# A change to a kernel

A Trainium2 kernel in Tile. Each change is traced through the code before it is run; then its result is given, and at the end why.

## The inputs

From the reference program:

~~~python
D_MODEL = 1024
BATCH = 1
SEQ = 256
DEPTH = 1
GLA_HEADS = 4
GLA_DK = 128
GLA_DV = 256
GLA_RANK = 16
GLA_TAU = 16.0
GLA_CHUNK = 64
GLA_QK = GLA_HEADS * GLA_DK
GLA_V = GLA_HEADS * GLA_DV
SGU_GROUPS = 8
SGU_CH = D_MODEL // SGU_GROUPS
SGU_W = SGU_GROUPS * SGU_CH
SGU_CHUNK = 128
PEER_HEADS = 8
PEER_NKEYS = 128
PEER_NEXP = PEER_NKEYS * PEER_NKEYS
PEER_DQ = 256
PEER_TOPK = 16
PEER_BLOCK = 128
EPS = 1e-6
IN_SIZES = (GLA_QK, GLA_QK, GLA_V, GLA_V, GLA_RANK, SGU_W, SGU_W, D_MODEL, D_MODEL)
IN_WIDTH = sum(IN_SIZES)
IN_SPLITS = [int(s) for s in np.cumsum(IN_SIZES)[:-1]]
DEPTH_2 = 2
GRID_W = 64
CTX_LEN = 256
ROPE_THETA = 10000.0
Q_BLOCK = 128
MLA_HEADS = 4
MLA_Q_RANK = 256
MLA_KV_RANK = 128
MLA_NOPE = 64
MLA_ROPE = 32
MLA_V = 64
DIFF_HEADS = 4
DIFF_QK = 32
DIFF_V = 2 * DIFF_QK
GQA_HEADS = 8
GQA_KV_HEADS = 2
GQA_DIM = 64
GQA_GROUP = GQA_HEADS // GQA_KV_HEADS
MIX_WIDTH = MLA_HEADS * MLA_V + DIFF_HEADS * DIFF_V + GQA_HEADS * GQA_DIM
def setup_inputs(seed=0):
    out = dict(first_inputs(seed))
    for name, value in second_inputs(seed + 1).items():
        if name != "x":
            out[name + "_2"] = value
    return out
def setup_inputs(seed=0):
    import zlib
    import numpy as np
    out = dict(_drawn_inputs(seed))
    spreads = {}
    factors = {'b_ada': 4.124,
     'norm1_w': 8.0,
     'w_alpha_up': 2.741,
     'b_alpha': 8.0,
     'gla_norm_w': 8.0,
     'sgu_ln_w': 8.0,
     'sgu_ln_b': 8.0,
     'sgu_b': 8.0,
     'norm2_w': 8.0,
     'peer_w_q': 8.0,
     'peer_keys1': 8.0,
     'peer_keys2': 8.0,
     'peer_down': 8.0,
     'peer_up': 8.0,
     'final_norm_w': 2.899,
     'g_attn_pre_2': 2.919,
     'g_mla_q_2': 8.0,
     'g_mla_kv_2': 6.572,
     'lambda_q2_2': 4.18,
     'lambda_k2_2': 7.059,
     'g_diff_sub_2': 24.616,
     'g_gqa_q_2': 8.0,
     'g_gqa_k_2': 8.0,
     'g_ffn_post_2': 2.893,
     'g_attn_post_2': 4.615,
     'lambda_q1_2': 8.0,
     'lambda_k1_2': 8.0}
    for name, (base, spread) in spreads.items():
        noise = np.random.default_rng([zlib.crc32(name.encode()), seed]).standard_normal(out[name].shape)
        drawn = base * np.exp(spread * noise) if base else spread * noise
        out[name] = __import__('jax').numpy.asarray(drawn.astype(out[name].dtype))
    for name, factor in factors.items():
        out[name] = (out[name] * factor).astype(out[name].dtype)
    return out
~~~

## The kernel

This version passes the check below. Parts that the changes do not touch are left out, as marked.

~~~python
import math
from contextlib import ExitStack
import numpy as np
import concourse.bass as bass
import concourse.tile as tile
from concourse import mybir
from concourse._compat import with_exitstack
F32 = mybir.dt.float32
F32R = mybir.dt.float32r
I32 = mybir.dt.int32
BF16 = mybir.dt.bfloat16
U32 = mybir.dt.uint32
# ... lines 13 to 16 left out
P = 128
T = 256
D = 1024
KD = 8
EPS = 1e-6
FFN = 2816
U = 1024
NFT = FFN // 128
MLA_SCALE = 1.0 / math.sqrt(96)
DIFF_SCALE = 1.0 / math.sqrt(32)
GQA_SCALE = 1.0 / math.sqrt(64)
# ... lines 28 to 37 left out
               ("apre", 16), ("apost", 16), ("fpre", 16), ("fpost", 16), ("sgu_b", 8)])
_layout(ROWS, [("gla", 1024), ("lnw", 1024), ("lnb", 1024), ("fin", 1024)]
        + [(f"{n}{l}", w) for l in range(2) for n, w in
           (("mq", 256), ("mkv", 128), ("dsub", 64), ("gq", 64), ("gk", 64),
            ("lq1", 32), ("lk1", 32), ("lq2", 32), ("lk2", 32))])
_layout(CST, [("ident", 128), ("tri", 128), ("iota", 16),
              ("cs", 64), ("ss", 64), ("cl", 128), ("sl", 128)])
def drain(g):
    for _ in g:
        pass
def merge(*gens):
    live = [[0.0, i, g] for i, g in enumerate(gens)]
    while live:
        e = min(live)
        try:
# ... lines 53 to 58 stand in the diff
def chain(*gens):
    for g in gens:
        yield from g
class Kern:
    def __init__(self, ctx, tc, a):
        self.tc, self.nc, self.a, self.ctx = tc, tc.nc, a, ctx
        self.dbg = a.get("_dbg")
    def dump(self, name, ap):
        if self.dbg is not None and name in self.dbg:
            self.nc.sync.dma_start(out=self.dbg[name], in_=ap)
    def dump2(self, name, ts):
        if self.dbg is not None and name in self.dbg:
            for t in range(2):
                self.nc.sync.dma_start(out=self.dbg[name][:, t, :], in_=ts[t])
    def pool(self, ctx, name, bufs=1, **kw):
        p = ctx.enter_context(self.tc.tile_pool(name=name, bufs=bufs, **kw))
        if DBG_POOLS is not None:
            DBG_POOLS.append((name, p))
        return p
    def setup(self):
        nc, a = self.nc, self.a
        self.per = self.pool(self.ctx, "per")
        self.small = self.pool(self.ctx, "small", 4)
        self.raw = self.pool(self.ctx, "raw", 4)
        self.rowp = self.pool(self.ctx, "rowp", 2)
        self.ps = self.pool(self.ctx, "ps", 4, space=PSUM)
        self.acc = self.pool(self.ctx, "acc", 4, space=PSUM)
        per = self.per
        self.xt = per.tile([P, 2, D], F32, name="xt")
        self.cvec = per.tile([P, KD, 3], F32, name="cvec")
# ... lines 89 to 91 left out
        for t in range(2):
            nc.sync.dma_start(out=self.xt[:, t, :], in_=a["x"][t * P:(t + 1) * P, :])
# ... lines 94 to 98 left out
        th = self.small.tile([P, KD, 3], F32, tag="cv", name="cvt")
        self.sil = per.tile([P, KD, 3], F32, name="sil")
        nc.scalar.activation(th, self.cvec, AF.Tanh, scale=0.5)
        nc.vector.scalar_tensor_tensor(self.sil, th, 1.0, self.cvec, op0=ALU.add, op1=ALU.mult)
        self.lhs1 = per.tile([P, KD, 32], F32, name="lhs1")
        self.lhs2 = per.tile([P, KD, 32], F32, name="lhs2")
# ... lines 105 to 119 left out
    def load(self, src, n=U):
        t = self.raw.tile([P, U], F32, tag="raw", name="raw")
        self.nc.sync.dma_start(out=t[:, :n], in_=src)
        return t
    def weight(self, src, n, split):
        nc = self.nc
        raw = self.load(src, n)
# ... lines 127 to 139 left out
    def sl(op, f):
# ... lines 141 to 145 left out
    def pst(self, shape, name="ps"):
        return self._ps(self.ps, shape, "ps", name)
# ... lines 148 to 158 left out
    def act_acc(self, name="acc"):
        return self.acc.tile([P, 512], F32, tag="acc", name=name)
    def ada_group(self, w, g, lhs, nv, mod, bias):
        nc = self.nc
        ps = self.pst([P, 512], "ada")
# ... lines 164 to 217 left out
    def operand(self, pool, shape, tag, split, bufs=None):
        kw = {} if bufs is None else {"bufs": bufs}
        if split:
            return (pool.tile(shape, F32R, tag=tag + "h", name=tag + "h", **kw),
                    pool.tile(shape, F32R, tag=tag + "l", name=tag + "l", **kw))
        return (pool.tile(shape, F32, tag=tag, name=tag, **kw),)
    def put(self, op, f, src, scale=1.0):
        nc = self.nc
        if scale == 1.0:
            nc.scalar.copy(f(op[0]), src)
        else:
            nc.scalar.activation(f(op[0]), src, AF.Copy, scale=scale)
        if len(op) == 2:
            if scale == 1.0:
                nc.vector.tensor_sub(f(op[1]), src, f(op[0]).bitcast(F32))
            else:
                nc.vector.scalar_tensor_tensor(f(op[1]), src, scale, f(op[0]).bitcast(F32),
                                               op0=ALU.mult, op1=ALU.subtract)
    def norm_T(self, x, s_col, b_col, op, name):
# ... lines 237 to 244 left out
        for kp in range(4):
# ... lines 246 to 250 left out
            for q in range(2):
                k = 2 * kp + q
                nc.scalar.activation(op[0][:, k, :], ps[:, q, :], AF.Identity,
                                     scale=s_col[:, k:k + 1], bias=b_col[:, k:k + 1])
                if len(op) == 2:
                    tmp = self.scratch()[:, :T]
# ... lines 257 to 260 left out
    def tok_T(self, xtok, op, scale=1.0):
# ... lines 262 to 270 left out
    def tok_block(self, op, src, N, split, pool=None, tag=None):
        pss = [self._ps(self.ps if pool is None else pool, [P, N], "ps" if tag is None else tag, f"blk{t}") for t in range(2)]
        nu = 4
        for u in range(nu):
            w = self.weight(src[u], 2 * N, split)
            wv = self.sl(w, lambda z: z[:, :2 * N].rearrange("p (k n) -> p k n", k=2))
            for t in range(2):
                for k in range(2):
                    kk = u * 2 + k
                    self.mm(pss[t], self.pairs(self.sl(op, lambda z: z[:, kk, t * P:(t + 1) * P]),
                                               self.sl(wv, lambda z: z[:, k, :])),
                            kk == 0, kk == KD - 1)
            yield (2.6 if split else 3.4) * N / 512
        self.blk = pss
    def block1(self):
        nc, a = self.nc, self.a
        with ExitStack() as cs:
            self.hilo = self.pool(cs, "hiloA", 3)
            A = self.pool(cs, "A", 17)
            self.scratch = lambda: A.tile([P, D], F32, tag="b4", name="scr")
            self.h2 = self.peer.tile([P, 2, D], F32, name="h2")
            drain(self.ada_group(a["w_ada"], 0, self.lhs1, 1, self.mod1, self.col("b_ada")))
# ... lines 293 to 295 left out
            hT = self.operand(A, [P, KD, T], "hT", True, bufs=1)
            drain(self.norm_T(self.xt, s1, m[:, 0:8], hT, "n1"))
# ... lines 298 to 305 left out
            drain(self.tok_T(lambda t: self.mg[t], mT, 0.5))
            for b in range(2):
                drain(self.tok_block(mT, a["w1b"][12 + b], 512, True))
                for t in range(2):
                    sl = slice(b * 512, (b + 1) * 512)
                    tmp = self.scratch()[:, :512]
# ... lines 312 to 320 left out
    def proj1(self, A, hT):
        nc, a = self.nc, self.a
        w1 = a["w1b"]
        split = True
# ... lines 325 to 342 left out
        ps = self.pst([P, T], "alr")
# ... lines 344 to 397 left out
        for b in range(2):
            blk = yield from block(b)
# ... lines 400 to 403 left out
        for b in range(2):
            blk = yield from block(2 + b)
# ... lines 406 to 412 left out
        for b in range(2):
            blk = yield from block(4 + b)
# ... lines 415 to 417 left out
        for b in range(2):
            blk = yield from block(6 + b)
# ... lines 420 to 422 left out
        for b in range(2):
            blk = yield from block(8 + b)
            for t in range(2):
                th = self.scratch()[:, :512]
                nc.scalar.activation(th, blk[t], AF.Tanh, scale=0.5)
                sl = slice(b * 512, (b + 1) * 512)
                nc.vector.scalar_tensor_tensor(o[t][:, sl], th, 1.0, o[t][:, sl], op0=ALU.add, op1=ALU.mult)
        for b in range(2):
            blk = yield from block(10 + b)
            for t in range(2):
                th = self.scratch()[:, :512]
                nc.scalar.activation(th, blk[t], AF.Tanh, scale=0.5)
                sl = slice(b * 512, (b + 1) * 512)
# ... lines 436 to 529 left out
    def topk(self, A):
        nc, a = self.nc, self.a
        hT = self.operand(A, [P, KD, T], "hT", True)
# ... lines 533 to 537 left out
        self.slots = []
        for h in range(8):
# ... lines 540 to 548 left out
            for t in range(2):
# ... lines 550 to 552 left out
                sc = A.tile([P, 2, P], F32, tag="sc", name="sc", bufs=4)
# ... lines 554 to 595 left out
        nc.vector.tensor_tensor(oh, oh, vif.unsqueeze(2).to_broadcast([P, 2, 16, 16]), op=ALU.mult)
# ... lines 597 to 652 left out
    def layer_consts(self, W, l):
# ... lines 654 to 664 left out
        pr = self.small.tile([P, 2, 32], F32, tag="lpr", name="lpr", bufs=1)
        for i in range(2):
            nc.vector.tensor_mul(pr[:, i, :], d[f"lq{i + 1}"], d[f"lk{i + 1}"])
        nc.vector.reduce_sum(lam, pr, axis=AX.X)
# ... lines 669 to 684 left out
    def w4(W, n):
        return W.tile([P, 1024], F32, tag="w4", name="w4", bufs=7)[:, :n]
    def rope(self, dst, src, H, hd, key, W):
        nc = self.nc
        half = hd // 2
        cs = self.c("cs" if key == "s" else "cl").rearrange("p (t d) -> p t d", t=2)
        sn = self.c("ss" if key == "s" else "sl").rearrange("p (t d) -> p t d", t=2)
        t2 = self.w4(W, 1024).rearrange("p (t d) -> p t d", t=2)[:, :, :H * hd].rearrange("p t (h d) -> p t h d", h=H)
        for t in range(2):
            nc.vector.tensor_tensor(t2[:, t, :, 0:half], src[:, t, :, half:hd],
                                    sn[:, t, 0:half].unsqueeze(1).to_broadcast([P, H, half]), op=ALU.mult)
            nc.vector.tensor_tensor(t2[:, t, :, half:hd], src[:, t, :, 0:half],
                                    sn[:, t, half:hd].unsqueeze(1).to_broadcast([P, H, half]), op=ALU.mult)
            nc.vector.tensor_tensor(src[:, t], src[:, t], cs[:, t, :].unsqueeze(1).to_broadcast([P, H, hd]), op=ALU.mult)
            for d, f in dst(t):
                nc.vector.tensor_tensor(d, f(src[:, t]), f(t2[:, t]), op=ALU.add)
    def transposed(self, srcs, rows):
        ps = self.pst([rows, len(srcs), P], "tr")
        for i, s in enumerate(srcs):
            self.nc.tensor.transpose(ps[:, i, :], s, self.ident)
        return ps
    def lowrank(self, W, src, n, g, tag):
        nc = self.nc
        ss = self.small.tile([P, 2], F32, tag="ss", name="ss")
        cn = self.w4(W, 512).rearrange("p (t d) -> p t d", t=2)
        for t in range(2):
            junk = self.rowp.tile([P, D], BF16, tag="junk", name="junk", bufs=1)
            nc.scalar.activation(junk[:, :n], src[:, t, :], AF.Square, accum_out=ss[:, t:t + 1])
        r = self.rstd(ss, 2, n, tag)
        for t in range(2):
            nc.vector.scalar_tensor_tensor(cn[:, t, :n], src[:, t, :], r[:, t:t + 1], g, op0=ALU.mult, op1=ALU.mult)
        nf = n // P
        ct = self.w4(W, 512).rearrange("p (t d) -> p t d", t=2)
        ps = self.pst([P, nf, 2, P], "lr")
        for f in range(nf):
            for t in range(2):
                nc.tensor.transpose(ps[:, f, t, :], cn[:, t, f * P:(f + 1) * P], self.ident)
        nc.scalar.copy(ct[:, :nf, :], ps.rearrange("p f t c -> p f (t c)"))
        return ct
    def gqa_norm(self, W, src, H, g, tag):
        nc = self.nc
        sq = self.w4(W, 1024).rearrange("p (t d) -> p t d", t=2)[:, :, :H * 64].rearrange("p t (h d) -> p t h d", h=H)
        rr = self.small.tile([P, 2 * H], F32, tag=f"rr{H}", name="rr", bufs=2)
        rv = rr.rearrange("p (t h) -> p t h", t=2)
        for t in range(2):
            nc.scalar.activation(sq[:, t], src[:, t], AF.Square)
            nc.vector.reduce_sum(rv[:, t, :], sq[:, t], axis=AX.X)
        self.rstd(rr, 2 * H, 64, tag)
        for t in range(2):
            nc.vector.tensor_tensor(src[:, t], src[:, t], g.unsqueeze(1).to_broadcast([P, H, 64]), op=ALU.mult)
            nc.vector.tensor_tensor(src[:, t], src[:, t], rv[:, t, :].unsqueeze(2).to_broadcast([P, H, 64]), op=ALU.mult)
    def stack(self, W, src, order):
        nc = self.nc
        s = self.w4(W, 768).rearrange("p (h x d) -> p h x d", h=8, x=3)
        sr = s.bitcast(F32R)
        i = order.index("h")
        for x, o in enumerate(order):
            if o == "h":
# ... lines 743 to 859 stand in the diff
        for i, kT in enumerate(keys):
# ... lines 861 to 877 stand in the diff
        for j in range(2 * nk):
            nc.tensor.transpose(ps[:, j, :], pr[:, j * P:(j + 1) * P], self.ident)
        if eng:
            nc.scalar.copy(PT[:, :2 * nk, qt * P:(qt + 1) * P], ps)
        else:
            nc.vector.tensor_copy(PT[:, :2 * nk, qt * P:(qt + 1) * P], ps)
    def attn_diff(self, st, l, W, kvs, dd):
        nc, d = self.nc, st["d"]
        qdS = self.q["qdS"]
        nk = len(kvs)
        for h in range(4):
            PT = self.w4(W, 1024).rearrange("p (j q) -> p j q", j=4)
            rec = []
            for qt in range(2):
                qs = slice(qt * P, (qt + 1) * P)
                (p0, s0), (p1, s1) = [self.softmax(W, (qdS[:, 2 * h + s, qs],), [(k["kdS"][:, 2 * h + s, :],) for k in kvs], nk)
                                      for s in range(2)]
                c = self.small.tile([P, 2], F32, tag="nls", name="nls", bufs=6)
                nc.vector.reciprocal(c[:, 0:1], s1)
                nc.vector.scalar_tensor_tensor(c[:, 0:1], c[:, 0:1], s0, d["nlam"], op0=ALU.mult, op1=ALU.mult)
                nc.vector.reciprocal(c[:, 1:2], s0)
                nc.vector.scalar_tensor_tensor(p0, p1, c[:, 0:1], p0, op0=ALU.mult, op1=ALU.add)
                rec.append(c[:, 1:2])
                self.probT(p0, PT, qt, nk, True)
                yield 2.0
            po = self.pst([P, 2, 64], "pd")
            for qt in range(2):
                for j in range(2 * nk):
                    kv = kvs[j // 2]
                    nc.tensor.matmul(po[:, qt, :], PT[:, j, qt * P:(qt + 1) * P],
                                     kv["kB"][:, j % 2, h * 64:(h + 1) * 64], start=j == 0, stop=j == 2 * nk - 1)
                nc.vector.tensor_scalar(dd[:, qt, h, :], po[:, qt, :], rec[qt], None, op0=ALU.mult)
            yield 1.5
    def attn_pair(self, st, W, yT, tile_i, qf, kf, vf, kvs):
        nc = self.nc
        nk = len(kvs)
        PTs = []
        for i in range(2):
            PT = self.w4(W, 1024).rearrange("p (j q) -> p j q", j=4)
            PTs.append(PT)
            for qt in range(2):
                qs = slice(qt * P, (qt + 1) * P)
                pr, s = self.softmax(W, self.sl(qf(i), lambda z: z[:, qs]), [kf(k, i) for k in kvs], nk)
                r = self.small.tile([P, 1], F32, tag="rs", name="rs", bufs=6)
                nc.vector.reciprocal(r, s)
                self.scale_rows(pr, r, st, 2 * i + qt)
                self.probT(pr, PT, qt, nk, qt == 0)
                yield 2.0
        po = self.pst([P, T], "po")
        for j in range(2 * nk):
            for i in range(2):
                nc.tensor.matmul(po[64 * i:64 * i + 64, :], vf(kvs[j // 2], j % 2, i), PTs[i][:, j, :],
# ... lines 930 to 939 stand in the diff
        sqf = sq.rearrange("p t (h d) -> p t h d", h=4)
        for t in range(2):
            nc.scalar.activation(sqf[:, t], dd[:, t], AF.Square)
            nc.vector.reduce_sum(ss[:, 4 * t:4 * t + 4], sqf[:, t], axis=AX.X)
        self.rstd(ss, 8, 64, f"ds{l}")
        nc.vector.tensor_tensor(ddf, ddf, ss.unsqueeze(2).to_broadcast([P, 8, 64]), op=ALU.mult)
        nc.vector.tensor_tensor(ddf, ddf, d["dsub"].unsqueeze(1).to_broadcast([P, 8, 64]), op=ALU.mult)
        ps = self.pst([P, 2, 2, P], "ddT")
        for f in range(2):
            for t in range(2):
                nc.tensor.transpose(ps[:, f, t, :], dd[:, t, 2 * f:2 * f + 2, :].rearrange("p h d -> p (h d)"), self.ident)
        self.put(yT, lambda z: z[:, 2:4, :], ps.rearrange("p f t c -> p f (t c)"))
        qmT, qgT = self.q["qmT"], self.q["qgT"]
        for hp in range(2):
            yield from self.attn_pair(
                st, W, yT, hp, lambda i: self.sl(qmT, lambda z: z[:, 2 * hp + i, :]),
                lambda k, i: self.sl(k["kmT"], lambda z: z[:, 2 * hp + i, :]),
                lambda k, kt, i: k["vm"][:, kt, 2 * hp + i, :], kvs)
        for hp in range(4):
            g = hp // 2
            rw = slice(64 * g, 64 * g + 64)
            yield from self.attn_pair(
                st, W, yT, 4 + hp, lambda i: self.sl(qgT, lambda z: z[rw, (2 * hp + i) % 4, :]),
                lambda k, i: self.sl(k["kgT"], lambda z: z[rw, 0, :]),
                lambda k, kt, i: k["kB"][:, kt, 384 + 64 * g:384 + 64 * g + 64], kvs)
# ... lines 965 to 983 stand in the diff
        x = st["x"]
# ... lines 985 to 1006 stand in the diff
            yield from self.tok_block(yT, a["w2o"][l, b], 512, split, self.acc, "acc")
            for t in range(2):
                banks[t][b] = self.blk[t]
        self.post(x, banks, gv, "pa")
        self.dump(f"{st['n']}a{l}", x)
        yield 3.0
        fT = self.operand(W, [P, KD, T], "bT", split)
        yield from self.norm_T(x, cc[:, 2, :], m[:, 24:32], fT, "f")
        gv = self.bcast_row(self.scratch(), cc[:, 3, :])
        banks = [[self.act_acc(f"f{t}{b}") for b in range(2)] for t in range(2)]
        with ExitStack() as fs:
            F = self.pool(fs, f"F{st['n']}{l}")
            outer = self.hilo
            if split:
                self.hilo = self.pool(fs, f"hiloF{l}", 5)
            for ft in range(NFT):
                ps = self.pst([P, 2, T], "gu")
                for g in range(2):
                    w = self.weight(a["wgu"][l, ft, g], U, split)
                    wv = self.sl(w, lambda z: z.rearrange("p (k n) -> p k n", k=8))
                    for k in range(KD):
                        self.mm(ps[:, g, :], self.pairs(self.sl(wv, lambda z: z[:, k, :]),
                                                        self.sl(fT, lambda z: z[:, k, :])), k == 0, k == KD - 1)
                th = F.tile([P, T], F32, tag="fth", name="fth", bufs=2)
                nc.scalar.activation(th, ps[:, 0, :], AF.Tanh, scale=0.5)
                nc.vector.scalar_tensor_tensor(th, th, 1.0, ps[:, 0, :], op0=ALU.add, op1=ALU.mult)
                hid = self.operand(F, [P, T], "hid", split, bufs=3)
                if split:
                    h32 = F.tile([P, T], F32, tag="h32", name="h32", bufs=2)
                    nc.vector.scalar_tensor_tensor(h32, th, 0.5, ps[:, 1, :], op0=ALU.mult, op1=ALU.mult)
                    nc.scalar.copy(hid[0], h32)
# ... lines 1038 to 1040 left out
                yield 5.1 if split else 6.8
                wd = self.weight(a["wd"][l, ft], U, split)
                for t in range(2):
                    for b in range(2):
                        self.mm(banks[t][b], self.pairs(self.sl(hid, lambda z: z[:, t * P:(t + 1) * P]),
                                                        self.sl(wd, lambda z: z[:, b * 512:(b + 1) * 512])),
                                ft == 0, ft == NFT - 1)
                yield 2.6 if split else 3.4
            self.hilo = outer
        self.post(x, banks, gv, "pf")
        self.dump(f"{st['n']}{l}", x)
        yield 3.0
    def run(self):
        nc, a = self.nc, self.a
        self.setup()
        self.b2 = self.pool(self.ctx, "b2")
        def ada2(l):
            return chain(*[self.ada_group(a["w_ada2"][l], g, self.lhs2, 2, self.mod2[l], self.col("b_ada2", 48 * l, 48))
                           for g in range(3)])
        with ExitStack() as cs:
            self.peer = self.pool(cs, "peer")
            self.block1()
            self.ring = self.pool(cs, "ring", 7)
            self.dot = self.ring.tile([P, 2, P], F32, name="dot", bufs=1)
            with ExitStack() as ts:
                self.hilo = self.pool(ts, "hiloT", 3)
# ... lines 1067 to 1095 stand in the diff
def body(ctx, tc, a):
    Kern(ctx, tc, a).run()
def _rope_tables():
    f = np.float32
    t = np.arange(T)
    row, col = (t // 64).astype(f), (t % 64).astype(f)
    out = []
    for rot in (32, 64):
        q = rot // 4
        inv = (f(10000.0) ** (-np.arange(q, dtype=f) / f(q))).astype(f)
        ang = np.concatenate([row[:, None] * inv, col[:, None] * inv], axis=1).astype(f)
        c, s = np.cos(ang).astype(f), np.sin(ang).astype(f)
        for z in (np.concatenate([c, c], 1), np.concatenate([-s, s], 1)):
            out.append(z.reshape(2, P, rot).transpose(1, 0, 2).reshape(P, 2 * rot))
    return out
def _constants():
# ... lines 1112 to 1114 left out
    same = (i[:, None] // 64) == (i[None, :] // 64)
# ... lines 1116 to 1118 left out
    msk = np.stack([low & same, low], 1).astype(np.int32)
# ... lines 1120 to 1122 left out
def _units(w):
    p = _pk(w)
    return np.stack([p[:, 2 * u:2 * u + 2].reshape(P, -1) for u in range(4)])
def _col(v):
    return v.reshape(-1, P).T
def _layout_inputs(i):
# ... lines 1129 to 1132 left out
    r["cvec"] = np.stack([_col(i["c"][0]), _col(i["c_2"][0]), _col(i["c_ctx_2"])], 2)
# ... lines 1134 to 1161 left out
    for l in range(2):
        w = i["w_in_2"][l]
        q_a, ckv, dq, dk, dv, gq, gk, gv = (w[:, s:e] for s, e in (
# ... lines 1165 to 1196 left out
~~~

## The check

Each version is built for the chip and then run in the instruction-level simulator with its race detector on. The run must end, and the outputs must be finite and agree with the reference within bounds. A version can fail by a data race, a semaphore race, a deadlock, NaN or inf, wrong values, a read of memory that it has not written, or a refusal by the build. The simulator fills memory that was never written with NaN and refuses most reads of bytes that still belong to an earlier tile. Tile gives a tile its slot at its first write; tiles of one tag take their slots in the order in which the code first writes them, while other ready work may be reordered; a deadlock over slots is found when the kernel is built. The race detector takes semaphore waits and drains, with what follows from them, as order. Queue order serves between TensorE's matmuls and transposes, except in the row-tile case below; on another engine it does not order a compute instruction's write after an earlier compute instruction's read, whatever the distance. It also counts as data races, when nothing orders them, two engines on one PSUM bank and 32-partition quadrant, reads included; two matmuls from different row tiles of one tiling mode into one bank and quadrant; and two Pool instructions in which different Q7 cores both read or both write the same 16 partitions, the cores being counted from each operand's start partition. A wait on an engine's compute instruction covers its earlier compute instructions. Most reads of SBUF or PSUM bytes last written under another tensor's name are refused, padding included.

## Change 1, to the kernel above

~~~diff
--- before.py
+++ after.py
@@ -53,6 +53,18 @@
             e[0] += next(e[2])
         except StopIteration:
             live.remove(e)
+def together(*gens):
+    live = [[0.0, i, g] for i, g in enumerate(gens)]
+    now = 0.0
+    while live:
+        e = min(live)
+        if e[0] > now:
+            yield e[0] - now
+            now = e[0]
+        try:
+            e[0] += next(e[2])
+        except StopIteration:
+            live.remove(e)
 def slow(g, f):
     for y in g:
         yield y * f
@@ -743,117 +755,144 @@
                 nc.scalar.copy(sr[:, :, x, :], src)
         nc.vector.tensor_sub(sr[:, :, order.index("l"), :], src, s[:, :, i, :])
         return s
-    def kv_tok(self, st, l, W, K, op):
-        nc, a, d = self.nc, self.a, st["d"]
+    def project(self, op, src, N, split, dst):
+        yield from self.tok_block(op, src, N, split, self.acc, "acc")
+        dst.append(self.blk)
+    def keys_diff(self, st, K, kA, kd, n):
+        nc = self.nc
+        if st["rope"]:
+            self.rope(lambda t: [(kd[:, t], lambda z: z)], kd, 8, 32, "s", self.W)
+            yield 1.0
+        kdS = K.tile([96, 8, T], F32R, tag=f"kdS{n}", name=f"kdS{n}")
+        for t in range(2):
+            yield from self.stack_T(kd[:, t], "hlh", kdS, t)
+        return kdS
+    def stack_T(self, src, order, dst, t):
+        s = self.stack(self.W, src, order)
+        yield 0.6
+        for b in range(2):
+            ps = self.transposed([s[:, 4 * b + i].rearrange("p x d -> p (x d)") for i in range(4)], 96)
+            self.nc.scalar.copy(dst[:, 4 * b:4 * b + 4, t * P:(t + 1) * P], ps)
+        yield 1.0
+    def kv_gen(self, st, l, K, op, proj):
+        nc, a, d, W = self.nc, self.a, st["d"], self.W
+        split, rope, n = st["split"], st["rope"], st["n"]
+        kv = st[f"kv{l}"] = {}
+        kA = K.tile([P, 2, 160], F32, tag="kA", name="kA", bufs=1)
+        kd = self.w4(W, 512).rearrange("p (t h d) -> p t h d", t=2, h=8)
+        kB = kv["kB"] = K.tile([P, 2, 512], F32, tag=f"kB{n}", name=f"kB{n}")
+        vm = kv["vm"] = K.tile([P, 2, 4, 64], F32, tag=f"vm{n}", name=f"vm{n}")
+        yield from self.tok_block(op, a["w2a"][l], 416, split, self.acc, "acc")
+        for t in range(2):
+            nc.scalar.copy(kd[:, t], self.blk[t][:, 160:416].rearrange("p (h d) -> p h d", h=8))
+            nc.scalar.copy(kA[:, t, :], self.blk[t][:, 0:160])
+        def diff():
+            kv["kdS"] = yield from self.keys_diff(st, K, kA, kd, n)
+        yield from together(proj[0], diff())
+        def mla():
+            ct = self.lowrank(W, kA[:, :, 0:128], 128, d["mkv"], f"kv{l}")
+            wkvb = self.load(a["wkvb"][l], 512)[:, :512]
+            yield 2.0
+            km = self.w4(W, 768).rearrange("p (t h d) -> p t h d", t=2, h=4)
+            for t in range(2):
+                ps = self.pst([P, 512], "kvb")
+                nc.tensor.matmul(ps, ct[:, 0, t * P:(t + 1) * P], wkvb, start=True, stop=True)
+                pv = ps.rearrange("p (h x d) -> p h x d", h=4, x=2)
+                nc.scalar.copy(km[:, t, :, 0:64], pv[:, :, 0, :])
+                nc.scalar.copy(vm[:, t, :, :], pv[:, :, 1, :])
+            kpe = kA[:, :, 128:160].unsqueeze(2)
+            if rope:
+                self.rope(lambda t: [(kpe[:, t], lambda z: z)], kpe, 1, 32, "s", W)
+            for t in range(2):
+                nc.vector.tensor_copy(km[:, t, :, 64:96], kpe[:, t].to_broadcast([P, 4, 32]))
+            yield 2.0
+            kv["kmT"] = kmT = self.operand(K, [96, 4, T], f"kmT{n}", True)
+            for t in range(2):
+                self.put(kmT, lambda z: z[:, :, t * P:(t + 1) * P],
+                         self.transposed([km[:, t, h, :] for h in range(4)], 96))
+            yield 1.5
+        def gqa():
+            gk = kB[:, :, 256:384].rearrange("p t (h d) -> p t h d", h=2)
+            self.gqa_norm(W, gk, 2, d["gk"], f"gk{l}")
+            yield 1.0
+            if rope:
+                self.rope(lambda t: [(gk[:, t], lambda z: z)], gk, 2, 64, "l", W)
+                yield 1.0
+            kv["kgT"] = kgT = self.operand(K, [P, 1, T], f"kgT{n}", True)
+            self.put(kgT, lambda z: z[:, 0, :].rearrange("p (t c) -> p t c", t=2),
+                     self.transposed([kB[:, t, 256:384] for t in range(2)], P))
+            yield 1.0
+        def projB():
+            yield from self.tok_block(op, a["w2b"][l], 512, split, self.acc, "acc")
+            for t in range(2):
+                nc.scalar.copy(kB[:, t, :], self.blk[t])
+        yield from together(projB(), proj[1])
+        yield from together(proj[2], mla())
+        return gqa
+    def q_gens(self, st, l, Q, op):
+        nc, a, d, W = self.nc, self.a, st["d"], self.W
         split, rope = st["split"], st["rope"]
-        kA = self.w4(W, 832).rearrange("p (t d) -> p t d", t=2)
-        n = f"{st['n']}{l}"
-        kB = K.tile([P, 2, 512], F32, name=f"kB{n}")
-        keep = st["keep"]
-        km = (K.tile([P, 768], F32, name=f"km{n}") if keep else self.w4(W, 768)).rearrange("p (t h d) -> p t h d", t=2, h=4)
-        vm = K.tile([P, 2, 4, 64], F32, name=f"vm{n}")
-        kd = (K.tile([P, 512], F32, name=f"kd{n}") if keep else self.w4(W, 512)).rearrange("p (t h d) -> p t h d", t=2, h=8)
-        yield from self.tok_block(op, a["w2a"][l], 416, split)
-        for t in range(2):
-            nc.scalar.copy(kA[:, t, 0:160], self.blk[t][:, 0:160])
-            nc.scalar.copy(kd[:, t], self.blk[t][:, 160:416].rearrange("p (h d) -> p h d", h=8))
-        yield from self.tok_block(op, a["w2b"][l], 512, split)
-        for t in range(2):
-            nc.scalar.copy(kB[:, t, :], self.blk[t])
-        if rope:
-            self.rope(lambda t: [(kd[:, t], lambda z: z)], kd, 8, 32, "s", W)
-        ct = self.lowrank(W, kA[:, :, 0:128], 128, d["mkv"], f"kv{l}")
-        wkvb = self.load(a["wkvb"][l], 512)[:, :512]
-        yield 2.0
-        for t in range(2):
-            ps = self.pst([P, 512], "kvb")
-            nc.tensor.matmul(ps, ct[:, 0, t * P:(t + 1) * P], wkvb, start=True, stop=True)
-            pv = ps.rearrange("p (h x d) -> p h x d", h=4, x=2)
-            nc.scalar.copy(km[:, t, :, 0:64], pv[:, :, 0, :])
-            nc.scalar.copy(vm[:, t, :, :], pv[:, :, 1, :])
-        kpe = kA[:, :, 128:160].unsqueeze(2)
-        if rope:
-            self.rope(lambda t: [(kpe[:, t], lambda z: z)], kpe, 1, 32, "s", W)
-        for t in range(2):
-            nc.vector.tensor_copy(km[:, t, :, 64:96], kpe[:, t].to_broadcast([P, 4, 32]))
-        gk = kB[:, :, 256:384].rearrange("p t (h d) -> p t h d", h=2)
-        self.gqa_norm(W, gk, 2, d["gk"], f"gk{l}")
-        if rope:
-            self.rope(lambda t: [(gk[:, t], lambda z: z)], gk, 2, 64, "l", W)
-        yield 2.0
-        st[f"kv{l}"] = dict(kB=kB, km=km, vm=vm, kd=kd)
-    def kv_T(self, kv, W, K, n):
-        nc = self.nc
-        kmT = self.operand(K, [96, 4, T], f"kmT{n}", True)
-        kdS = K.tile([96, 8, T], F32R, name=f"kdS{n}")
-        kgT = self.operand(K, [P, 1, T], f"kgT{n}", True)
-        for t in range(2):
-            ts = slice(t * P, (t + 1) * P)
-            s = self.stack(W, kv["kd"][:, t], "hlh")
-            for b in range(2):
-                ps = self.transposed([s[:, 4 * b + i].rearrange("p x d -> p (x d)") for i in range(4)], 96)
-                nc.scalar.copy(kdS[:, 4 * b:4 * b + 4, ts], ps)
-            self.put(kmT, lambda z: z[:, :, ts], self.transposed([kv["km"][:, t, h, :] for h in range(4)], 96))
-            self.put(kgT, lambda z: z[:, :, ts], self.transposed([kv["kB"][:, t, 256:384]], P))
+        q = self.q = {}
+        qA = Q.tile([P, 2, 512], F32, name="qA")
+        qB = Q.tile([P, 2, 512], F32, name="qB")
+        dq = qA[:, :, 256:512].rearrange("p t (h d) -> p t h d", h=8)
+        def projA():
+            yield from self.tok_block(op, a["w2c"][l, 0], 512, split, self.acc, "acc")
+            for t in range(2):
+                nc.scalar.activation(qA[:, t, 256:512], self.blk[t][:, 256:512], AF.Copy, scale=DIFF_SCALE)
+                nc.scalar.copy(qA[:, t, 0:256], self.blk[t][:, 0:256])
+        def diff():
+            if rope:
+                self.rope(lambda t: [(dq[:, t], lambda z: z)], dq, 8, 32, "s", W)
+                yield 1.0
+            q["qdS"] = Q.tile([96, 8, T], F32R, name="qdS")
+            for t in range(2):
+                yield from self.stack_T(dq[:, t], "hhl", q["qdS"], t)
+        def projB():
+            yield from self.tok_block(op, a["w2c"][l, 1], 512, split, self.acc, "acc")
+            for t in range(2):
+                nc.scalar.copy(qB[:, t, :], self.blk[t])
+        def mla():
+            ct = self.lowrank(W, qA[:, :, 0:256], 256, d["mq"], f"q{l}")
+            wqb = self.load(a["wqb"][l].rearrange("p k n -> p (k n)"), 768)[:, :768].rearrange("p (k n) -> p k n", k=2)
             yield 2.0
-        kv.update(kmT=kmT, kdS=kdS, kgT=kgT)
-    def q_part(self, st, l, W, Q, op):
-        nc, a, d = self.nc, self.a, st["d"]
-        split, rope = st["split"], st["rope"]
-        qA = self.w4(W, 1024).rearrange("p (t d) -> p t d", t=2)
-        qB = self.w4(W, 1024).rearrange("p (t d) -> p t d", t=2)
-        yield from self.tok_block(op, a["w2c"][l, 0], 512, split)
-        dq = qA[:, :, 256:512].rearrange("p t (h d) -> p t h d", h=8)
-        for t in range(2):
-            nc.scalar.copy(qA[:, t, 0:256], self.blk[t][:, 0:256])
-            nc.scalar.activation(qA[:, t, 256:512], self.blk[t][:, 256:512], AF.Copy, scale=DIFF_SCALE)
-        if rope:
-            self.rope(lambda t: [(dq[:, t], lambda z: z)], dq, 8, 32, "s", W)
-        qdS = Q.tile([96, 8, T], F32R, name="qdS")
-        for t in range(2):
-            s = self.stack(W, dq[:, t], "hhl")
-            for b in range(2):
-                ps = self.transposed([s[:, 4 * b + i].rearrange("p x d -> p (x d)") for i in range(4)], 96)
-                nc.scalar.copy(qdS[:, 4 * b:4 * b + 4, t * P:(t + 1) * P], ps)
-        self.q = dict(qdS=qdS)
-        yield from self.tok_block(op, a["w2c"][l, 1], 512, split)
-        for t in range(2):
-            nc.scalar.copy(qB[:, t, :], self.blk[t])
-        ct = self.lowrank(W, qA[:, :, 0:256], 256, d["mq"], f"q{l}")
-        yield 2.0
-        wqb = self.load(a["wqb"][l].rearrange("p k n -> p (k n)"), 768)[:, :768].rearrange("p (k n) -> p k n", k=2)
-        qm = self.w4(W, 768).rearrange("p (t h d) -> p t h d", t=2, h=4)
-        for t in range(2):
-            ps = self.pst([P, 384], "qb")
-            for f in range(2):
-                nc.tensor.matmul(ps, ct[:, f, t * P:(t + 1) * P], wqb[:, f, :], start=f == 0, stop=f == 1)
-            nc.scalar.activation(qm[:, t], ps.rearrange("p (h d) -> p h d", h=4), AF.Copy, scale=MLA_SCALE)
-        if rope:
-            qpe = qm[:, :, :, 64:96]
-            self.rope(lambda t: [(qpe[:, t], lambda z: z)], qpe, 4, 32, "s", W)
-        qmT = self.operand(Q, [96, 4, T], "qmT", True)
-        for t in range(2):
-            self.put(qmT, lambda z: z[:, :, t * P:(t + 1) * P], self.transposed([qm[:, t, h, :] for h in range(4)], 96))
-        yield 2.0
-        gq = qB.rearrange("p t (h d) -> p t h d", h=8)
-        g = self.small.tile([P, 64], F32, tag="gqs", name="gqs", bufs=1)
-        nc.vector.tensor_scalar(g, d["gq"], GQA_SCALE, None, op0=ALU.mult)
-        self.gqa_norm(W, gq, 8, g, f"gq{l}")
-        qg = self.w4(W, 1024).rearrange("p (t a k d) -> p t a k d", t=2, a=4, k=2)
-        def halves(k):
-            return lambda z: z[:, 4 * k:4 * k + 4, :]
-        if rope:
-            self.rope(lambda t: [(qg[:, t, :, k, :], halves(k)) for k in range(2)], gq, 8, 64, "l", W)
-        else:
-            for t in range(2):
-                for k in range(2):
-                    nc.vector.tensor_copy(qg[:, t, :, k, :], gq[:, t, 4 * k:4 * k + 4, :])
-        qgT = self.operand(Q, [P, 4, T], "qgT", True)
-        for t in range(2):
-            self.put(qgT, lambda z: z[:, :, t * P:(t + 1) * P],
-                     self.transposed([qg[:, t, i].rearrange("p k d -> p (k d)") for i in range(4)], P))
-        yield 2.0
-        self.q.update(qmT=qmT, qgT=qgT)
+            qm = self.w4(W, 768).rearrange("p (t h d) -> p t h d", t=2, h=4)
+            for t in range(2):
+                ps = self.pst([P, 384], "qb")
+                for f in range(2):
+                    nc.tensor.matmul(ps, ct[:, f, t * P:(t + 1) * P], wqb[:, f, :], start=f == 0, stop=f == 1)
+                nc.scalar.activation(qm[:, t], ps.rearrange("p (h d) -> p h d", h=4), AF.Copy, scale=MLA_SCALE)
+            yield 2.0
+            if rope:
+                qpe = qm[:, :, :, 64:96]
+                self.rope(lambda t: [(qpe[:, t], lambda z: z)], qpe, 4, 32, "s", W)
+                yield 1.0
+            q["qmT"] = qmT = self.operand(Q, [96, 4, T], "qmT", True)
+            for t in range(2):
+                self.put(qmT, lambda z: z[:, :, t * P:(t + 1) * P], self.transposed([qm[:, t, h, :] for h in range(4)], 96))
+            yield 2.0
+        def gqa():
+            gq = qB.rearrange("p t (h d) -> p t h d", h=8)
+            g = self.small.tile([P, 64], F32, tag="gqs", name="gqs", bufs=1)
+            nc.vector.tensor_scalar(g, d["gq"], GQA_SCALE, None, op0=ALU.mult)
+            self.gqa_norm(W, gq, 8, g, f"gq{l}")
+            yield 3.0
+            qg = self.w4(W, 1024).rearrange("p (t a k d) -> p t a k d", t=2, a=4, k=2)
+            def halves(k):
+                return lambda z: z[:, 4 * k:4 * k + 4, :]
+            if rope:
+                self.rope(lambda t: [(qg[:, t, :, k, :], halves(k)) for k in range(2)], gq, 8, 64, "l", W)
+                yield 3.0
+            else:
+                for t in range(2):
+                    for k in range(2):
+                        nc.vector.tensor_copy(qg[:, t, :, k, :], gq[:, t, 4 * k:4 * k + 4, :])
+            q["qgT"] = qgT = self.operand(Q, [P, 4, T], "qgT", True)
+            for t in range(2):
+                self.put(qgT, lambda z: z[:, :, t * P:(t + 1) * P],
+                         self.transposed([qg[:, t, i].rearrange("p k d -> p (k d)") for i in range(4)], P))
+            yield 2.0
+        return projA, diff, projB, mla, gqa
     def softmax(self, W, lhs, keys, nk):
         nc = self.nc
         ps = self._ps(self.acc, [P, nk * T], "acc", "S")
@@ -861,17 +900,15 @@
             self.mm(ps[:, i * T:(i + 1) * T], self.pairs(lhs, kT), True, True)
         st = self.small.tile([P, 2], F32, tag="sst", name="sst", bufs=12)
         nc.vector.tensor_reduce(st[:, 0:1], ps, axis=AX.X, op=ALU.max, negate=True)
-        pr = self.Q.tile([P, nk * T], F32, tag="prob", name="prob", bufs=5)
+        pr = self.Q.tile([P, nk * T], F32, tag="prob", name="prob", bufs=4)
         nc.scalar.activation(pr, ps, AF.Exp, bias=st[:, 0:1], accum_out=st[:, 1:2])
         return pr, st[:, 1:2]
     def scale_rows(self, x, r, st, i):
         nc = self.nc
-        if not st["split"]:
+        if not st["split"] or i % 2:
             nc.scalar.activation(x, x, AF.Copy, scale=r)
-        elif i == 0:
+        else:
             nc.vector.tensor_scalar(x, x, r, None, op0=ALU.mult)
-        else:
-            nc.gpsimd.tensor_scalar(x, x, r, None, op0=ALU.mult)
     def probT(self, pr, PT, qt, nk, eng):
         nc = self.nc
         ps = self.pst([P, 2 * nk, P], "PT")
@@ -930,10 +967,10 @@
                                  start=j == 0, stop=j == 2 * nk - 1)
         self.put(yT, lambda z: z[:, tile_i, :], po)
         yield 2.0
-    def attention(self, st, l, W, kvs, yT):
+    def attention(self, st, l, W, kvs, yT, beside):
         nc, d = self.nc, st["d"]
         dd = self.Q.tile([P, 2, 4, 64], F32, tag="dd", name="dd", bufs=1)
-        yield from self.attn_diff(st, l, W, kvs, dd)
+        yield from together(self.attn_diff(st, l, W, kvs, dd), beside)
         sq = self.w4(W, 512).rearrange("p (t d) -> p t d", t=2)
         ss = self.small.tile([P, 8], F32, tag="ssd", name="ssd", bufs=2)
         ddf = dd.rearrange("p t h d -> p (t h) d")
@@ -965,19 +1002,18 @@
     def post(self, x, banks, gv, name):
         nc = self.nc
         ss = self.small.tile([P, 2, 2], F32, tag="ssp", name="ssp", bufs=2)
+        tmp = [self.scratch() for t in range(2)]
         for t in range(2):
             for b in range(2):
+                sl = slice(b * 512, (b + 1) * 512)
                 junk = self.rowp.tile([P, D], BF16, tag="junk", name="junk", bufs=1)
                 nc.scalar.activation(junk[:, :512], banks[t][b], AF.Square, accum_out=ss[:, t, b:b + 1])
+                nc.vector.tensor_mul(tmp[t][:, sl], banks[t][b], gv[:, sl])
         r = self.small.tile([P, 2], F32, tag="ss", name="ss")
         nc.vector.tensor_add(r, ss[:, :, 0], ss[:, :, 1])
         self.rstd(r, 2, D, name)
         for t in range(2):
-            for b in range(2):
-                sl = slice(b * 512, (b + 1) * 512)
-                tmp = self.scratch()[:, :512]
-                nc.vector.scalar_tensor_tensor(tmp, banks[t][b], r[:, t:t + 1], gv[:, sl], op0=ALU.mult, op1=ALU.mult)
-                nc.gpsimd.tensor_add(x[:, t, sl], x[:, t, sl], tmp)
+            nc.vector.scalar_tensor_tensor(x[:, t, :], tmp[t], r[:, t:t + 1], x[:, t, :], op0=ALU.mult, op1=ALU.add)
     def layer(self, st, l, W, K, only_kv=False):
         nc, a = self.nc, self.a
         split = st["split"]
@@ -985,22 +1021,26 @@
         st["d"] = self.layer_consts(W, l)
         cc = self.attn_cols(st, l)
         m = self.mod2[l][:, st["v"], :]
-        hT = self.operand(W, [P, KD, T], "bT", split)
+        if only_kv:
+            hT = (self.b2.tile([P, KD, T], F32, tag="cx", name="chT"),)
+        else:
+            hT = self.operand(W, [P, KD, T], "bT", split)
         yield from self.norm_T(x, cc[:, 0, :], m[:, 0:8], hT, "b")
-        yield from self.kv_tok(st, l, W, K, hT)
+        self.W = W
         if only_kv:
+            nothing = [iter(())] * 3
+            late = yield from self.kv_gen(st, l, K, hT, nothing)
+            yield from late()
             return
         with ExitStack() as qs:
             Q = self.Q = self.pool(qs, f"Q{st['n']}{l}")
-            KT = self.pool(qs, f"KT{st['n']}{l}")
-            yield from self.kv_T(st[f"kv{l}"], W, KT, "s")
-            kvs = [st[f"kv{l}"]]
-            if "other" in st:
-                kvs.append(dict(st["other"][f"kv{l}"]))
-                yield from self.kv_T(kvs[1], W, KT, "o")
-            yield from self.q_part(st, l, W, Q, hT)
+            if K is None:
+                K = self.pool(qs, f"KV{l}")
+            pA, diff, pB, mla, gqa = self.q_gens(st, l, Q, hT)
+            late = yield from self.kv_gen(st, l, K, hT, [pA(), diff(), pB()])
+            kvs = [st[f"kv{l}"]] + ([st["other"][f"kv{l}"]] if "other" in st else [])
             yT = self.operand(W, [P, KD, T], "bT", split)
-            yield from self.attention(st, l, W, kvs, yT)
+            yield from self.attention(st, l, W, kvs, yT, chain(mla(), late(), gqa()))
         gv = self.bcast_row(self.scratch(), cc[:, 1, :])
         banks = [[None, None], [None, None]]
         for b in range(2):
@@ -1067,29 +1107,28 @@
                 A = self.pool(ts, "T")
                 self.scratch = lambda: A.tile([P, D], F32, tag="scr", name="scr", bufs=2)
                 merge(self.topk(A), slow(ada2(0), 4.0))
-            B = self.pool(cs, "B")
             W = self.pool(cs, "Wc", 1)
             self.scratch = lambda: self.w4(W, D)
             self.hilo = None
-            self.sc = dict(n="xc", v=1, split=False, rope=False, keep=True)
+            self.sc = dict(n="xc", v=1, split=False, rope=False)
             def ctx_gen():
-                cx = B.tile([P, 2, D], F32, name="cx")
+                cx = self.b2.tile([P, 2, D], F32, tag="cx", name="cx")
                 sc = self.sc
                 sc["x"] = cx
                 nc.sync.dma_start(out=cx, in_=a["ctx"].rearrange("(t p) d -> p t d", t=2))
                 yield from self.layer(sc, 0, W, self.b2)
-                yield from ada2(1)
-                yield from self.layer(sc, 1, W, self.b2, only_kv=True)
             merge(self.peer_gen(), ctx_gen())
         with ExitStack() as cs:
             W = self.pool(cs, "Wx")
             self.scratch = lambda: self.w4(W, D)
             self.hilo = self.pool(cs, "hiloC", 3)
-            sx = dict(n="x", x=self.xt, v=0, split=True, rope=True, keep=False, other=self.sc)
+            sx = dict(n="x", x=self.xt, v=0, split=True, rope=True, other=self.sc)
             for l in range(2):
-                with ExitStack() as ks:
-                    KVx = self.pool(ks, f"KVx{l}")
-                    drain(self.layer(sx, l, W, KVx))
+                if l == 0:
+                    merge(self.layer(sx, l, W, None), slow(ada2(1), 2.0))
+                else:
+                    drain(self.layer(self.sc, 1, W, self.b2, only_kv=True))
+                    drain(self.layer(sx, l, W, None))
             for t in range(2):
                 nc.sync.dma_start(out=a["out"][t * P:(t + 1) * P, :], in_=self.xt[:, t, :])
 @with_exitstack
~~~

### Trace

**1. The hunks, in order.**
- `together`: a new interleaver of generators; changes emission order only.
- `project`, `keys_diff`, `stack_T`, `kv_gen`: replace `kv_tok` and `kv_T`; projections move from tag `ps` to tag `acc`; `kA` [P,2,160], `kB{n}`, `vm{n}`, `kdS{n}`, `kmT{n}`, `kgT{n}` become tagged tiles of pool `K`, with `n = st["n"]` and no layer number.
- `q_gens`: replaces `q_part`; `qA`, `qB` move from `w4` to pool `Q`.
- `softmax`: `prob` bufs 5 to 4.
- `scale_rows`: the Pool branch goes; ScalarE or VectorE only.
- `attention`: `attn_diff` runs with `beside`.
- `post`: two whole scratch tiles; a VectorE read of `banks[t][b]` beside the ScalarE read; the Pool add goes.
- `layer`: with `only_kv`, `hT` is tile `chT` of `b2`, tag `cx`; `K` is opened inside `qs`.
- `run`: pool `B` goes; `cx` moves to `b2`, tag `cx`; `ada2(1)` and context layer 1 move to the second phase.

**2. Tag `cx`: how many slots?** `self.b2 = self.pool(self.ctx, "b2")` takes the default `bufs=1`. Neither `self.b2.tile([P, 2, D], F32, tag="cx", name="cx")` nor `self.b2.tile([P, KD, T], F32, tag="cx", name="chT")` passes `bufs`. Both are 8192 bytes per partition (2·1024·4 and 8·256·4). One slot serves both, so the first write of `chT` needs every access to `cx` finished.

**3. Who writes `chT`, and from what?** `drain(self.layer(self.sc, 1, W, self.b2, only_kv=True))` sets `x = st["x"]`, which is `cx`, and calls `self.norm_T(x, cc[:, 0, :], m[:, 0:8], hT, "b")`. The printed loop is `for kp in range(4)`, with `nc.scalar.activation(op[0][:, k, :], ps[:, q, :], ...)` for k = 2kp+q. The first write of `chT` is at kp=0, q=0. With `only_kv` the layer returns after `late()`, so the only readers of `cx` left are inside `norm_T`.

**4. Does `norm_T` read `x` after that first write?** Lines 237 to 244 and 246 to 250, which decide this, are left out. The printed form constrains it: the scale `s_col[:, k:k + 1]` is per feature after the transpose, while the per-token factor belongs before it, when tokens are on partitions.
- If a normalised copy is made before the loop, all reads of `cx` precede the write, and the slot is freed in time.
- If each kp reads `x` itself, the reads for kp=1..3 depend on `ps` slots. That tag has 4 slots and the loop has 4 trips, so one [P,2,256] fp32 bank per trip (2048 bytes) lets all four fill before the first evacuation.
- A cycle would need a read of `x`, on whatever engine, that has to follow the first `chT` write; the printed loop shows none.

No deadlock follows from the printed lines.

**5. Tags `kBxc`, `vmxc`, `kdSxc`, `kmTxch/l`, `kgTxch/l`, `kA` in `b2`.** Each has one slot, used for layer 0 and then layer 1. The layer-0 tiles are last read in the attention of `layer(sx, 0)`, through `st["other"]["kv0"]`. `merge(...)` for l=0 ends before `drain(self.layer(self.sc, 1, ...))` is emitted, so each layer-1 write comes after the last layer-0 reader. `kv1` of the context is complete, `kgT` included through `yield from late()`, before `layer(sx, 1)` builds `kvs`.

**6. `mod2[1]` before its readers.** `ada2(1)` is now drained inside the l=0 `merge`. Both layer-1 calls come later. `layer(sx, 0)` reads only `mod2[0]`. The order holds.

**7. The shared `self.blk`.** In `together(projB(), proj[1])` the second generator is q `diff()`, which has no projection. `proj[0]` is `pA()`, paired with kv `diff`; `proj[2]` is `pB()`, paired with kv `mla`. Only one `tok_block` is live at a time. `self.blk = pss` is set after the last yield, and the copies follow in the same `next`. No wrong bank is picked up.

**8. Tag `acc`, 4 banks.** The `w2a` block takes 2 ([P,416]), evacuated by the four copies of the two `nc.scalar.copy` lines before `pA` starts. `pA` takes 2, then `projB` 2, then `pB` 2, each evacuated before the next is emitted. During attention `softmax` holds 2 per `qt` ([P,512] fp32 for nk=2, one bank each), and `beside` uses only `pst`. The ring never needs a fifth live bank.

**9. Writers before readers.**
- `kA[:, t, :]` gets columns 0:160; `mla` reads 0:128 and 128:160.
- `qA` is fully written in `projA` before q `diff` starts.
- `km` gets 0:64 by copy and 64:96 by broadcast.
- `dd` is normalised after `together` ends; `q["qmT"]`, `q["qgT"]`, `k["kgT"]` are read later still.
- `kB` is [dv 0:256, gk 256:384, gv 384:512]; `late()` rewrites 256:384 while `attn_diff` reads `h*64:(h+1)*64` below 256. The columns are disjoint.
- The new `kgT` put views [P,256] as [P,2,128], matching `transposed` of two sources: t-major token order.

**10. Tag `w4`, 7 slots, x path.** During attention `attn_diff` holds one `PT` per head. `mla` holds `cn`, `ct`, then `ct`, `qm`, then `qm` and the rope `t2`; `gqa` holds `sq`, then `qg` and `t2`. The peak is about 4 live tiles. In `kv_gen` the peak is `kd`, `t2`, `s`; then `cn`, `ct`, `km`, `t2`. In the context path `peer_gen` shares the emission and most of its lines are left out. `post` holds `gv` and two `tmp`: 3 of 7.

**11. Tag `raw`, 4 slots.** `wkvb` is held across `yield 2.0`. In the split path `pB` yields 2.6 per unit: at time 0 it loads one weight, then `mla` loads `wkvb` and resumes at 2.0, before the second weight at 2.6. `ada2(1)` adds its own loads at slowed pace. `wqb` is held over one yield with no projection beside it. Four slots suffice for these.

**12. `hT` and `yT` share tag `bT`.** `yT` is first written by `self.put(yT, ...)` after `attn_diff`; the last `hT` reader is `pB`, emitted earlier. The slot is free by then.

**13. `prob` at 4.** `attn_diff` holds `p0`, `p1` per `qt`; both are consumed by the `scalar_tensor_tensor` and `probT` of the same trip. Two live tiles fit in four slots.

**14. `post`: two engines on one bank?** ScalarE `Square` and `nc.vector.tensor_mul` both read `banks[t][b]`. The Trainium skill, "PSUM — Partial Sum Buffer", counts read against read as a collision. Tile serialises same-bank pairs of two engines within one tensor, and both accesses name the same tile. `tensor_mul` has one PSUM input, which is legal. The value is (bank·gv)·r + x, as before up to rounding.

**15. Space.** On the x path `Q` gains `qA`, `qB` (8 KiB) and loses one `prob` (2 KiB). `KV` holds kB 4, vm 2, kA 1.25, kdS 8, kmT 8, kgT 2, about 25 KiB, against the old KVx 6 plus KT 36. `b2` holds 25 plus `cx` 8, against the old two layers of 11 each. The x path changes by about 0. In the first phase `b2` gains 11, `B` loses 8, `KT` loses 18, `Q` gains about 7: a net fall. The full total cannot be formed.

**16. Weighing.** No printed line yields a certain fault. The riskiest new access is the first write of `chT` into the single `cx` slot, whose source is `cx` itself. It is closed by `for kp in range(4)` against four `ps` slots, and by the activation reading `ps`, not `x`. Next come slot pressure beside `peer_gen` and the SBUF limit, both unproven. The forecast is a pass, with a slot deadlock as the first alternative.

Verdict before the run: it passes the check (chance of passing: 62 in 100).

### Result

The version passed the check.

## Why change 1 passed

A near version deadlocked:

~~~text
DeadlockException: Deadlock detected!
Tile kdSxc_7827 (needed by I-7837, InstTensorCopy from kernel.py::775) is waiting for a slot of tag 'kdSxc' (without tag= or offset=, a tile's tag is its name) of pool 'b2' (bufs=1); all of that tag's slots are held by kdSxc_4051.
Tile kBxc_7755 (needed by I-7946, InstTensorCopy from kernel.py::828) is waiting for a slot of tag 'kBxc' (without tag= or offset=, a tile's tag is its name) of pool 'b2' (bufs=1); all of that tag's slots are held by kBxc_3969.
Tile lr_7959 (needed by I-7960, InstMatmult from kernel.py::733) is waiting for a slot of tag 'ps' of pool 'ps' (bufs=4); all of that tag's slots are held by tr_7832, tr_7838, tr_7858, tr_7864.
[cut]
~~~

From that version to this one (the hunks that bear on the fault; 5 others are left out):

~~~diff
--- before.py
+++ after.py
@@ -1109,11 +1113,9 @@
             self.sc = dict(n="xc", v=1, split=False, rope=False)
             def ctx_gen():
-                cx = B.tile([P, 2, D], F32, name="cx")
+                cx = self.b2.tile([P, 2, D], F32, tag="cx", name="cx")
                 sc = self.sc
                 sc["x"] = cx
                 nc.sync.dma_start(out=cx, in_=a["ctx"].rearrange("(t p) d -> p t d", t=2))
                 yield from self.layer(sc, 0, W, self.b2)
-                yield from ada2(1)
-                yield from self.layer(sc, 1, W, self.b2, only_kv=True)
             merge(self.peer_gen(), ctx_gen())
         with ExitStack() as cs:
@@ -1123,7 +1125,9 @@
             sx = dict(n="x", x=self.xt, v=0, split=True, rope=True, other=self.sc)
             for l in range(2):
-                with ExitStack() as ks:
-                    KVx = self.pool(ks, f"KVx{l}")
-                    drain(self.layer(sx, l, W, KVx))
+                if l == 0:
+                    merge(self.layer(sx, l, W, None), slow(ada2(1), 2.0))
+                else:
+                    drain(self.layer(self.sc, 1, W, self.b2, only_kv=True))
+                    drain(self.layer(sx, l, W, None))
             for t in range(2):
                 nc.sync.dma_start(out=a["out"][t * P:(t + 1) * P, :], in_=self.xt[:, t, :])
~~~

The change drops the layer number from the key and value tile names (`n = st["n"]`). The context's two layers therefore share tags such as `kdSxc` and `kBxc` in `b2`, which the message gives as bufs=1. The deciding rule is Tile's slot rule, shown in the message: a tile waits until the holder of its tag's slot has had its last access.

The layer-0 context tiles are read by the x path's layer-0 attention through `st["other"][f"kv{l}"]`. What keeps this right is `drain(self.layer(self.sc, 1, W, self.b2, only_kv=True))` under `else:`, emitted after `merge(self.layer(sx, l, W, None), ...)` for l=0.

The near version kept `yield from self.layer(sc, 1, W, self.b2, only_kv=True)` inside `ctx_gen`, ahead of the x path. There `kdSxc_7827` waited on `kdSxc_4051` and `kBxc_7755` on `kBxc_3969`, the layer-0 tiles, since only the two context layers make tiles of these tags.

The two `stack_T` calls of `keys_diff` make 2 × 2 = 4 `tr` tiles, each freed only by its copy into `kdS`. They are likely the four named as holding all `ps` slots, which blocked `lr_7959`. The x attention that would free the layer-0 tiles needs later `ps` tiles, so the cycle closes. A deadlock that Tile finds while building gives no program. The pass is a simulator result; a chip run is not run.

The trace in hindsight. The forecast was right. Step 5 decided it: layer-1 context writes follow the l=0 `merge`.

Step 5 is false for one tile: "last read in the attention of `layer(sx, 0)`" does not hold for `kA`, which is not stored in `kv` and is last read in `kv_gen`'s `mla`. Step 8's "`softmax` holds 2 per `qt`" is true of `attn_diff` only; `attn_pair` takes one `acc` bank per `qt`, which leaves its conclusion standing. The sums of steps 2 and 15 recount correctly (8192 bytes; 25.25 KiB).

Step 16 ranked `cx` riskiest; the near run deadlocked on step 5's tags.

Steps 4 and 16 rested on left-out `norm_T` lines, step 6 on `attn_cols`, steps 8 and 10 on `peer_gen`. The pass settles the `cx` slot, slot pressure beside `peer_gen`, and the SBUF fit.

To carry over. When a change makes two layers' tiles share a one-slot tag, find the last reader of the first tile, including readers in another stream, and check that the code emits it before the first write of the second tile.
